# A change to a kernel

A Trainium2 kernel in Tile. Each change is traced through the code before it is run; then its result is given, and at the end why.

## The inputs

From the reference program:

~~~python
D_MODEL = 1024
BATCH = 1
SEQ = 1024
DEPTH = 1
MEM_LEN = 256
D_MIX = D_MODEL
GM_WIDTH = D_MIX // 2
CHUNK = 128
GM_HEAD_DIM = 128
GM_HEADS = GM_WIDTH // GM_HEAD_DIM
SSM_WIDTH = D_MIX // 4
SSM_GROUP = 16
SSM_GROUPS = SSM_WIDTH // SSM_GROUP
SSM_STATE = 64
XA_WIDTH = D_MIX - GM_WIDTH - SSM_WIDTH
XA_HEADS = 4
XA_HEAD_DIM = XA_WIDTH // XA_HEADS
IN_WIDTH = 3 * GM_WIDTH + 2 * SSM_WIDTH + 2 * XA_WIDTH
SPLITS = (GM_WIDTH, 2 * GM_WIDTH, 3 * GM_WIDTH,
          3 * GM_WIDTH + SSM_WIDTH, 3 * GM_WIDTH + 2 * SSM_WIDTH,
          3 * GM_WIDTH + 2 * SSM_WIDTH + XA_WIDTH)
DN_ALPHA = (2 * DEPTH) ** 0.25
DN_BETA = (8 * DEPTH) ** -0.25
LN_EPS = 1e-5
DT_MIN = 0.001
DT_MAX = 0.1
kernel_name = "hybrid_gmlp_s5_memxattn_deepnorm"
_first_inputs = setup_inputs
_narrow_inputs = setup_inputs
~~~

The reference program's inputs, by name, type and shape:

~~~text
x: float32 [1, 1024, 1024]
mem: float32 [1, 256, 1024]
w_in: float32 [1, 1024, 2560]
gm_w_s: float32 [1, 4, 128, 128]
gm_b_s: float32 [1, 4, 128]
gm_ln_g: float32 [1, 4, 128]
gm_ln_b: float32 [1, 4, 128]
ssm_lam_re: float32 [1, 16, 64]
ssm_lam_im: float32 [1, 16, 64]
ssm_log_step: float32 [1, 16]
ssm_b_re: float32 [1, 16, 64, 16]
ssm_b_im: float32 [1, 16, 64, 16]
ssm_c_re: float32 [1, 16, 16, 64]
ssm_c_im: float32 [1, 16, 16, 64]
ssm_d: float32 [1, 256]
glu_w: float32 [1, 256, 256]
glu_b: float32 [1, 256]
xa_w_k: float32 [1, 1024, 256]
xa_w_v: float32 [1, 1024, 256]
w_out: float32 [1, 1024, 1024]
ln_g: float32 [1, 1024]
ln_b: float32 [1, 1024]
~~~

## The kernel

This version passes the check below. Parts that the changes do not touch are left out, as marked.

~~~python
import math
from contextlib import ExitStack
import concourse.bass as bass
import concourse.tile as tile
from concourse import mybir
from concourse.masks import make_identity
from concourse._compat import with_exitstack
F32 = mybir.dt.float32
F32R = mybir.dt.float32r
BF16 = mybir.dt.bfloat16
I32 = mybir.dt.int32
AF = mybir.ActivationFunctionType
ALU = mybir.AluOpType
AX = mybir.AxisListType
PSUM = bass.MemoryType.PSUM
P = 128
KT = 8
SEQ = 1024
ALPHA = 2.0 ** 0.25
LN_EPS = 1e-5
MAGIC = 1.5 * 2.0 ** 23
GRID = 1.5 * 2.0 ** 11
# ... lines 23 to 26 left out
TWO_PI = 6.283185005187988
PI_LO = 3.141592502593994
FL_E = 2.71828174591064453125
LN_FIX = 1.0 - math.log(FL_E)
@with_exitstack
def trunk_kernel(ctx, tc, xT, x, w_gq, w_kv, memT, w_fm, w_v, w_o,
# ... lines 33 to 35 left out
    V, S, G, T = nc.vector, nc.scalar, nc.gpsimd, nc.tensor
    EN = mybir.EngineType
# ... lines 38 to 40 left out
    def ordered(kind):
        order_st.close()
        if sets[kind]:
            order_st.enter_context(tc.manual_schedule(engines=set(sets[kind])))
    ordered("a")
    def mul(eng, o, a, b):
        eng.tensor_tensor(o, a, b, op=ALU.mult)
    def add(eng, o, a, b):
        eng.tensor_tensor(o, a, b, op=ALU.add)
    def sub(eng, o, a, b):
        eng.tensor_tensor(o, a, b, op=ALU.subtract)
    def split(hi, lo, src):
        S.copy(hi, src)
        sub(V, lo, src, hi.bitcast(F32))
    def open_pool(name, bufs=1, side="left", space=None):
        st = ExitStack()
        kw = dict(name=name, bufs=bufs)
        if space is not None:
            kw["space"] = space
        else:
            kw["side"] = side
        return st, st.enter_context(tc.tile_pool(**kw))
    dram_st, dpool = open_pool("xd", space=bass.MemoryType.DRAM)
    const_st, const = open_pool("const")
    stream_st, stream = open_pool("stream")
    xT_st, xpool = open_pool("xpool")
    base_st, base = open_pool("base", side="right")
# ... lines 68 to 72 left out
    def zbank(name):
        return psz.tile([P, 512], F32, tag="z", name=name)
    def ubank(name):
        return psu.tile([P, 512], F32, tag="u", name=name)
    LAG0, MEMLAG, SP0, MEM0 = 6.0, 5.0, 6.0, 11.0
    NRAW, NPC, NXR, NWARM = 4, 6, 4, 28
# ... lines 79 to 81 left out
    def launch(gen, spacing=0.0):
        pending.append((gen, spacing))
    def spawn(gen, lag=0.0):
        active.append([now[0] + lag, gen])
    def advance():
        while pending and gate[0] <= now[0]:
            gen, spacing = pending.pop(0)
            gate[0] = max(gate[0], now[0] - 4.0) + spacing
            active.append([now[0], gen])
        for job in list(active):
            if job[0] <= now[0]:
                lag = next(job[1], None)
                if lag is None:
                    active.remove(job)
                else:
                    job[0] = now[0] + lag
    def tick(cost):
        now[0] += cost
        advance()
    def drain():
        while active or pending:
            advance()
            now[0] += 0.5
    def load(src, name, shape=(P, 512), pool=None, tag="raw", bufs=NRAW):
        raw = (pool or stream).tile(list(shape), F32, tag=tag, bufs=bufs, name=f"r_{name}")
        nc.sync.dma_start(out=raw, in_=src)
        return raw
    def piece(src, name):
        raw = load(src, name)
        hi = stream.tile([P, 512], F32R, tag="hi", bufs=NPC, name=f"h_{name}")
        lo = stream.tile([P, 512], F32R, tag="lo", bufs=NPC, name=f"l_{name}")
        split(hi, lo, raw)
        return hi, lo
    def mm3(ps, sh, sl, mh, ml, start, stop, chk=False):
        kw = dict(skip_group_check=True) if chk else {}
        T.matmul(ps, lhsT=sh, rhs=mh, start=start, stop=False, **kw)
        T.matmul(ps, lhsT=sh, rhs=ml, start=False, stop=False, **kw)
        T.matmul(ps, lhsT=sl, rhs=mh, start=False, stop=stop, **kw)
    def mm3x2(ps, wh, wl, kt, first, last, skip=()):
        kw = [dict(skip_group_check=True) if h in skip else {} for h in range(2)]
        for h in range(2):
            T.matmul(ps[h], lhsT=wh, rhs=xh[:, kt, half[h]], start=first, stop=False, **kw[h])
            T.matmul(ps[h], lhsT=wh, rhs=xl[:, kt, half[h]], start=False, stop=False, **kw[h])
        for h in range(2):
            T.matmul(ps[h], lhsT=wl, rhs=xh[:, kt, half[h]], start=False, stop=last, **kw[h])
    xh = xpool.tile([P, KT, SEQ], F32R, name="xh")
    xl = xpool.tile([P, KT, SEQ], F32R, name="xl")
    X = base.tile([P, 16, P], F32, tag="zb", name="X")
    yx = base.tile([P, 2, SEQ], F32, tag="yx", name="yx")
    yb = base.tile([P, 2, SEQ], F32, tag="yb", name="yb")
    tok = [slice(t * P, t * P + P) for t in range(8)]
    half = [slice(0, 512), slice(512, 1024)]
    class Unit:
        def __init__(self, name, src, count, run, ahead=8):
            self.name, self.src, self.count, self.run = name, src, count, run
            self.ahead = ahead
            self.pcs = []
        def fetch(self, upto=8):
            while len(self.pcs) < min(self.count, upto):
                i = len(self.pcs)
                self.pcs.append(piece(self.src(i), f"{self.name}_{i}"))
    def run_units(units, after):
        for i, u in enumerate(units):
            u.fetch(u.ahead)
            u.run(u, units[i + 1] if i + 1 < len(units) else after)
    def fm(idx, name, evac, done=None):
        def run(u, nxt):
            ps = [zbank(f"z{name}{h}") for h in range(2)]
# ... lines 150 to 161 left out
        return Unit(name, lambda i: w_fm[:, idx, i], 2, run)
    def vu(h, evac, done):
        def run(u, nxt):
            ps = [zbank(f"zv{h}{t}") for t in range(4)]
            def mm(t, kt):
                ts = slice((4 * h + t) * P, (4 * h + t) * P + P)
                mm3(ps[t], xh[:, kt, ts], xl[:, kt, ts], *u.pcs[kt], kt == 0, kt == KT - 1)
# ... lines 169 to 184 left out
    def silu_to(dst, f):
        return lambda h, ps: S.activation(dst[:, f, half[h]], ps, AF.Silu)
    def raw_to(dst, f):
        return lambda h, ps: S.copy(dst[:, f, half[h]], ps)
    dummy = const.tile([P, 2], F32, name="dummy")
    V.memset(dummy, 0.0)
    def table(func):
        S.activation(dummy[:, 1:2], dummy[:, 0:1], func)
    warm = const.tile([P, P], BF16, name="warm")
# ... lines 194 to 197 left out
    qs = kvq.tile([P, 4, SEQ], F32R, name="qs")
    ident = const.tile([P, P], F32, name="ident")
    make_identity(nc, ident)
    nhalf = const.tile([P, 16], F32, name="nhalf")
    G.memset(nhalf, -0.5)
    kh = kvq.tile([P, 4, 256], F32R, name="kh")
    kl = kvq.tile([P, 4, 256], F32R, name="kl")
    vs = kvq.tile([P, 2, 4, P], F32R, name="vs")
    def q_evac():
        for f in range(2):
            for h in range(2):
                for hh in range(2):
                    src = qps[f][h][hh * 64:hh * 64 + 64]
                    S.activation(qs[0:64, 2 * f + hh, half[h]], src, AF.Copy, scale=0.125)
                for hh in range(2):
                    src = qps[f][h][hh * 64:hh * 64 + 64]
                    V.scalar_tensor_tensor(qs[64:128, 2 * f + hh, half[h]], src, 0.125,
                                           qs[0:64, 2 * f + hh, half[h]].bitcast(F32),
                                           op0=ALU.mult, op1=ALU.subtract)
    mh = mpool.tile([P, KT, 256], F32R, name="mh")
    ml = mpool.tile([P, KT, 256], F32R, name="ml")
    class KV:
        ahead = 2
        def __init__(self):
            self.pcs = []
        def fetch(self, upto=8):
            while len(self.pcs) < min(upto, 2):
                self.one()
        def mem_all(self):
            for kp in range(4):
                raw = load(memT[:, kp], f"m{kp}")
                split(mh[:, 2 * kp:2 * kp + 2].rearrange("p k m -> p (k m)"),
                      ml[:, 2 * kp:2 * kp + 2].rearrange("p k m -> p (k m)"), raw)
                yield MEMLAG
        def one(self):
            kp = len(self.pcs)
            self.pcs.append((piece(w_kv[:, 0, kp], f"wk{kp}"), piece(w_kv[:, 1, kp], f"wv{kp}")))
# ... lines 235 to 266 left out
    def xb_evac(f):
        def ev(h, ps):
            S.copy(zT[:, f, :, 64 * h:64 * h + 64], ps.rearrange("p (c s) -> p s c", s=8))
        return ev
    xd = dpool.tile([2 * P, 8, P], F32, name="xd")
    def xb_shuffle(f):
        def done():
            nc.sync.dma_start(out=xd[f * P:f * P + P], in_=zT[:, f])
            if f == 1:
                for s in range(8):
                    nc.sync.dma_start(out=X[16 * (7 - s):16 * (8 - s)],
                                      in_=xd[:, s].rearrange("(g c) k -> c g k", c=16))
        return done
    xb = [fm(10 + f, f"xb{f}", xb_evac(f), xb_shuffle(f)) for f in range(2)]
    wT = const.tile([P, 4, P], F32, name="wT")
    gmg = const.tile([P, 4], F32, name="gmg")
    glub = const.tile([P, 2], F32, name="glub")
    gluw = const.tile([P, 2, 256], F32, name="gluw")
    tbias = const.tile([P, 4, P], F32, name="tbias")
    B1 = const.tile([P, 16, 16], F32, name="B1")
    B2 = const.tile([P, 16, 16], F32, name="B2")
    Cc1 = const.tile([P, 16, 16], F32, name="Cc1")
    Cc2 = const.tile([P, 16, 16], F32, name="Cc2")
    wr = const.tile([P, 16, 9], F32, name="wr")
    wi = const.tile([P, 16, 9], F32, name="wi")
    Fr = const.tile([P, 16, 8], F32, name="Fr")
    Fi = const.tile([P, 16, 8], F32, name="Fi")
    sn = const.tile([P, 16, 33], F32, name="sn")
    cn = const.tile([P, 16, 33], F32, name="cn")
    r8 = const.tile([P, 16], F32, name="r8")
    ddiag = const.tile([16, 16, 16], F32, name="ddiag")
    def ssm_params():
        spt = tp.tile([P, 3, 16], F32, name="spt")
        nc.sync.dma_start(out=spt, in_=sp)
        lre, lim, lst = spt[:, 0], spt[:, 1], spt[:, 2]
        dk = tp.tile([16, 256], F32, name="dk")
        nc.sync.dma_start(out=dk, in_=dsk)
        for t, src in ((B1, b1), (B2, b2), (Cc1, c1), (Cc2, c2)):
            nc.sync.dma_start(out=t, in_=src)
        yield LAG0
        n33i = tp.tile([P, 33], I32, name="n33i")
        n33 = tp.tile([P, 33], F32, name="n33")
# ... lines 309 to 312 left out
        et = tp.tile([P, 2, 16], F32, name="et")
# ... lines 314 to 317 left out
        def t16(name):
            return tp.tile([P, 16], F32, name=name)
# ... lines 320 to 341 left out
        EE = tp.tile([P, 2, 16], F32, name="EE")
        rr = tp.tile([P, 2, 16], F32, name="rr")
        cc = tp.tile([P, 2, 16], F32, name="cc")
        mul(V, EE[:, 0], lre, step)
        V.tensor_scalar(EE[:, 1], EE[:, 0], 8.0, None, op0=ALU.mult)
        G.tensor_tensor(rr, et, EE, op=ALU.pow)
        th, tl = t16("th"), t16("tl")
        thh = tp.tile([P, 16], F32R, name="thh")
        mul(V, th, lim, step)
        V.tensor_copy(thh, th)
        hf = thh.bitcast(F32)
        sub(V, tl, th, hf)
        p1, qq, sm, fh, fl = t16("p1"), t16("qq"), t16("sm"), t16("fh"), t16("fl")
        V.tensor_scalar(p1, hf, C1, None, op0=ALU.mult)
        V.tensor_scalar(qq, p1, MAGIC, MAGIC, op0=ALU.add, op1=ALU.subtract)
        sub(V, p1, p1, qq)
        V.tensor_scalar(sm, tl, C2, None, op0=ALU.mult)
        V.scalar_tensor_tensor(sm, hf, C3, sm, op0=ALU.mult, op1=ALU.add)
        V.scalar_tensor_tensor(sm, tl, C1, sm, op0=ALU.mult, op1=ALU.add)
# ... lines 361 to 364 left out
        ang = tp.tile([P, 16, 33], F32, name="ang")
        an2 = tp.tile([P, 16, 33], F32, name="an2")
# ... lines 367 to 376 left out
        S.activation(sn, ang, AF.Sin, scale=TWO_PI)
        S.activation(an2, ang, AF.Sin, scale=PI_LO)
# ... lines 379 to 385 left out
        rp = tp.tile([P, 16, 9], F32, name="rp")
# ... lines 387 to 393 left out
        yield 2.0
        V.tensor_scalar(d1, wr[:, :, 1], 1.0, None, op0=ALU.subtract)
        mul(V, fr, d1, a)
        mul(V, d2, wi[:, :, 1], b)
# ... lines 398 to 404 left out
        t8 = tp.tile(sh8, F32, name="t8")
# ... lines 406 to 414 left out
    kv = KV()
    spawn(ssm_params(), SP0)
    spawn(kv.mem_all(), MEM0)
    fps = [[ubank(f"gx{f}{h}") for h in range(2)] for f in range(2)]
    qps = [[zbank(f"q{f}{h}") for h in range(2)] for f in range(2)]
    fps += qps
    cuts = ((0, 256), (256, 512))
    def stage(kt):
        if kt == 0:
            ws, xs = [], []
            for i, (a, b) in enumerate(cuts):
                ws.append(load(w_gq[:, kt, a:b], f"wgq0{i}", shape=(P, 256)))
                if i == 0:
                    xs = [load(xT[:, kt, c:d], f"x0{c}", shape=(P, 256), pool=mpool, tag="xraw",
                               bufs=NXR) for c, d in cuts]
                    r1 = load(xT[:, kt, half[1]], "x01")
            wt = []
            for i, raw in enumerate(ws):
                wh = stream.tile([P, 256], F32R, tag="hi", bufs=NPC, name=f"h_wgq0{i}")
                wl = stream.tile([P, 256], F32R, tag="lo", bufs=NPC, name=f"l_wgq0{i}")
                V.tensor_copy(wh, raw)
                if i == 0:
                    for r, (c, d) in zip(xs, cuts):
                        S.copy(xh[:, 0, c:d], r)
                sub(V, wl, raw, wh.bitcast(F32))
                if i == 0:
                    for r, (c, d) in zip(xs, cuts):
                        sub(V, xl[:, 0, c:d], r, xh[:, 0, c:d].bitcast(F32))
                    S.copy(xh[:, 0, half[1]], r1)
                else:
                    sub(V, xl[:, 0, half[1]], r1, xh[:, 0, half[1]].bitcast(F32))
                wt += [(wh[:, 0:P], wl[:, 0:P]), (wh[:, P:256], wl[:, P:256])]
        else:
            wh, wl = piece(w_gq[:, kt], f"wgq{kt}")
            for h in range(2):
                split(xh[:, kt, half[h]], xl[:, kt, half[h]],
                      load(xT[:, kt, half[h]], f"x{kt}{h}", pool=mpool, tag="xraw", bufs=NXR))
            wt = [(wh[:, tok[f]], wl[:, tok[f]]) for f in range(4)]
        return wt
    def first_half(wt):
        def mm(f, w, x, a, b, start=False):
            T.matmul(fps[f][0][:, a:b], lhsT=wt[f][w], rhs=(xh, xl)[x][:, 0, a:b], start=start,
                     stop=False, skip_group_check=True)
        for w, x in ((0, 0), (1, 0), (0, 1)):
            for m, (a, b) in enumerate(cuts):
                mm(0, w, x, a, b, w + x + m == 0)
        for w, x in ((0, 0), (0, 1), (1, 0)):
            mm(1, w, x, 0, 512, w + x == 0)
    wts = [stage(0)]
    for kt in range(KT):
        wt = wts[kt]
        if kt < KT - 1:
            wts.append(stage(kt + 1))
        if kt == KT - 1:
            kv.fetch(1)
        for f in range(4):
            wh, wl = wt[f]
            if kt == 0 and f < 2:
                if f == 0:
                    first_half(wt)
                mm3(fps[f][1], wh, wl, xh[:, 0, half[1]], xl[:, 0, half[1]], True, False)
            else:
                mm3x2(fps[f], wh, wl, kt, kt == 0, kt == KT - 1,
                      skip=(0,) if f < 2 else ())
            if kt == KT - 1 and f < 2:
                for h in range(2):
                    S.activation(yx[:, f, half[h]], fps[f][h], AF.Silu)
        if kt < KT - 1:
            tick(5.2)
    kv.fetch(2)
    q_evac()
    table(AF.Exp)
    ordered("p")
    tick(5.2)
    run_units([kv], xb[0])
    drain()
    tmp_st.close()
    mem_st.close()
    ordered("p")
    att_st, att = open_pool("att", side="right")
    pts = {}
    last_att = [None]
    def s_unit(lt, hp):
        ps = ubank(f"s{lt}{hp}")
        for hh in range(2):
            qt = qs[:, 2 * hp + hh, tok[lt]]
            pv = ps[:, hh * 256:hh * 256 + 256]
            T.matmul(pv, lhsT=qt, rhs=kh[:, 2 * hp + hh], start=hh == 0, stop=False,
                     skip_group_check=True)
            T.matmul(pv, lhsT=qt, rhs=kl[:, 2 * hp + hh], start=False, stop=hh == 1,
                     skip_group_check=True)
        now[0] += 0.43
        ps3 = ps.rearrange("p (h m) -> p h m", h=2)
        nm = att.tile([P, 2], F32, tag="nm", bufs=3, name=f"nm{lt}{hp}")
        V.tensor_reduce(nm, ps3, axis=AX.X, op=ALU.max, negate=True)
        pr = att.tile([P, 2, 256], F32, tag="pr", bufs=3, name=f"pr{lt}{hp}")
        rs = att.tile([P, 2], F32, tag="rs", bufs=3, name=f"rs{lt}{hp}")
        for h in range(2):
            S.activation(pr[:, h], ps3[:, h], AF.Exp, bias=nm[:, h:h + 1], scale=1.0,
                         accum_out=rs[:, h:h + 1])
        yield 2.5
        ri = att.tile([P, 2], F32, tag="ri", bufs=3, name=f"ri{lt}{hp}")
        V.reciprocal(ri, rs)
        for h in range(2):
            V.tensor_scalar(pr[:, h], pr[:, h], ri[:, h:h + 1], None, op0=ALU.mult)
        yield 1.3
        tp = ubank(f"pt{lt}{hp}")
        for h in range(2):
            for m in range(2):
                T.transpose(tp[:, (h * 2 + m) * P:(h * 2 + m) * P + P],
                            pr[:, h, m * P:m * P + P], ident)
        now[0] += 0.43
        lq, lr = lt // 2, lt % 2
        if lr == 0:
            pts[(lq, hp)] = (att.tile([P, 4, 256], F32R, tag="pth", bufs=2, name=f"pth{lq}{hp}"),
                             att.tile([P, 4, 256], F32R, tag="ptl", bufs=2, name=f"ptl{lq}{hp}"))
        ph, pl = pts[(lq, hp)]
        tp3 = tp.rearrange("p (a l) -> p a l", a=4)
        S.copy(ph[:, :, tok[lr]], tp3)
        sub(V, pl[:, :, tok[lr]], tp3, ph[:, :, tok[lr]].bitcast(F32))
        if lr == 1:
            yield 3.8
            ps = ubank(f"av{lq}{hp}")
            for h in range(2):
                for m in range(2):
                    for n, pp in enumerate((ph, pl)):
                        T.matmul(ps[:, h * 256:h * 256 + 256], lhsT=vs[:, m, 2 * hp + h],
                                 rhs=pp[:, h * 2 + m], start=h + m + n == 0,
                                 stop=h + m + n == 3, skip_group_check=True)
            now[0] += 0.87
            cs = slice(lq * 256, lq * 256 + 256)
            ot = att.tile([P, 256], F32, tag="ot", bufs=2, name=f"ot{lq}{hp}")
            for h in range(2):
                last_att[0] = S.copy(ot[h * 64:h * 64 + 64], ps[64:128, h * 256:h * 256 + 256])
            for h in range(2):
                add(V, ot[h * 64:h * 64 + 64], ps[0:64, h * 256:h * 256 + 256],
                    ot[h * 64:h * 64 + 64])
            mul(V, yx[:, hp, cs], yx[:, hp, cs], ot)
    def token_bias():
        for t, src in ((wT, gm_wT), (gmg, gm_g), (glub, glu_b), (gluw, glu_w)):
            nc.sync.dma_start(out=t, in_=src)
        G.affine_select(out=wT, in_=wT, compare_op=ALU.is_ge, fill=0.0, base=0,
                        pattern=[[0, 4], [1, P]], channel_multiplier=-1)
        lnb = att.tile([P, 4], F32, name="lnb")
        nc.sync.dma_start(out=lnb, in_=gm_lnb)
        bs = att.tile([P, 4, P], F32, name="bs")
        nc.sync.dma_start(out=bs, in_=gm_bs)
        ones = att.tile([P, P], F32, name="ones")
        G.memset(ones, 1.0)
        yield 8.0
        tb = ubank("tb")
        T.matmul(tb, lhsT=ones, rhs=wT.rearrange("p h t -> p (h t)"), start=True, stop=True)
        now[0] += 0.85
        for h in range(4):
            V.scalar_tensor_tensor(tbias[:, h], tb[:, tok[h]], lnb[:, h:h + 1], bs[:, h],
                                   op0=ALU.mult, op1=ALU.add)
    quarter = {n: w_o[:, c, 4 * k:4 * k + 4] for n, c, k in
               (("a11", 0, 0), ("a12", 0, 1), ("a21", 1, 0), ("a22", 1, 1))}
    wsum = {n: dpool.tile([P, 4, 512], F32, name=f"ws_{n}") for n in ("s1", "s2", "s3", "s4")}
    def weight_sums(after):
        def copy(n, src):
            nc.sync.dma_start(out=wsum[n][0:1, 0, 0:8], in_=after)
            nc.sync.dma_start(out=wsum[n], in_=src)
        def plus(n, src):
            G.dma_start(out=wsum[n], in_=src, accum_op=ALU.add, max_dma_last_dim=8192)
        copy("s1", quarter["a21"])
        yield 9.0
        copy("s2", quarter["a11"])
        plus("s1", quarter["a22"])
        yield 9.0
        copy("s4", quarter["a12"])
        plus("s2", wsum["s1"])
        yield 9.0
        copy("s3", quarter["a21"])
        plus("s4", wsum["s2"])
        yield 9.0
        plus("s3", quarter["a11"])
    spawn(token_bias())
    gate[0] = now[0] + 4.0
    for hp in range(2):
        for lt in range(8):
            launch(s_unit(lt, hp), spacing=2.9)
    yt, nv = {}, {}
    gb0 = fm(0, "gb0", raw_to(yb, 0))
    gb1 = fm(1, "gb1", raw_to(yb, 1))
    v_units = [vu(h, lambda t, ps, h=h: v_evac(h, t, ps), lambda h=h: v_done(h)) for h in range(2)]
    run_units([*xb, gb0, gb1], v_units[0])
    drain()
# ... lines 603 to 606 left out
    ya = yap.tile([P, 4, SEQ], F32, name="ya")
    gm_st, gm = open_pool("gm", side="right")
    ssm_st, ss = open_pool("ss", side="right")
    NG = 4
    SH = [P, NG, 8, 16]
    Mt = [ss.tile([P, 8, NG * 16], F32, name=f"M{i}") for i in range(2)]
    for t in Mt:
        G.memset(t, 0.0)
    yT = ss.tile([P, 2, SEQ], F32, name="yT")
    def ssm_batch(bi):
        gs = slice(bi * NG, bi * NG + NG)
        def tl(name, shape=None, tag=None, bufs=1):
            return ss.tile(shape or [P, NG, P], F32, tag=tag or name, bufs=bufs, name=f"{name}{bi}")
        def v4(t):
            return t.rearrange("p g (a b) -> p g a b", b=16)
# ... lines 622 to 642 left out
        for g in range(NG):
            T.transpose(pps[:, tok[g]], L[:, g], ident)
        PP = tl("PP")
        S.copy(PP, pps.rearrange("p (g q) -> p g q", g=NG))
        kps = ubank(f"kp{bi}")
        g8 = bi // 2 * 8
        c8 = Cc1[:, g8:g8 + 8].rearrange("p g c -> p (g c)")
        for g in range(NG):
            T.matmul(kps[:, tok[g]], lhsT=L[:, g], rhs=c8, start=(g == 0), stop=(g == NG - 1),
                     skip_group_check=True)
        K = tl("K", [P, NG * 16], bufs=2)
# ... lines 654 to 657 left out
        M = Mt[bi % 2]
        for s in range(8):
            nc.sync.dma_start(out=M[16 * (7 - s):P, s], in_=K[0:16 * (s + 1)])
        now[0] += 1.2
        yield 5.0
# ... lines 663 to 669 left out
        for g in range(NG):
            T.matmul(ups[:, tok[g]], lhsT=PP[:, g], rhs=Xg[:, g], start=(g == 0),
                     stop=(g == NG - 1), skip_group_check=True)
        now[0] += 0.9
        v, t2, ju = tl("v"), tl("t2"), tl("ju", tag="PP")
        u3 = ups.rearrange("p (g c) -> p g c", g=NG)
        S.copy(ju[0:64], u3[64:128])
        S.activation(ju[64:128], u3[0:64], AF.Copy, scale=-1.0)
        mul(V, v, C, u3)
# ... lines 679 to 685 left out
        jg, H = tl("jg", tag="PP"), tl("H", tag="v")
        V.tensor_scalar(jg[0:64], t2[64:128], -1.0, None, op0=ALU.mult)
        V.tensor_copy(jg[64:128], t2[0:64])
        yield 2.0
# ... lines 690 to 693 left out
        yield 6.0
        yps = ubank(f"yp{bi}")
        for g in range(NG):
            T.matmul(yps[:, tok[g]], lhsT=Xg[:, g], rhs=M[:, :, g * 16:g * 16 + 16],
                     start=(g == 0), stop=False, skip_group_check=True)
            T.matmul(yps[:, tok[g]], lhsT=H[:, g], rhs=Q1[:, g], start=False,
                     stop=(g == NG - 1), skip_group_check=True)
        now[0] += 1.7
        if bi % 2 == 0:
            yt[bi // 2] = ss.tile([P, 8, P], F32, tag="ytok", name=f"ytok{bi // 2}")
# ... lines 704 to 706 left out
        if bi % 2 == 1:
            yield 2.5
            ft = bi // 2
            for sq in range(2):
                ps = ubank(f"yt{ft}{sq}")
                for s in range(4):
                    T.transpose(ps[:, tok[s]], yt[ft][:, sq * 4 + s], ident)
                dst = yT[:, ft].rearrange("p (c s) -> p s c", s=8)[:, sq * 4:sq * 4 + 4]
                V.tensor_copy(dst, ps.rearrange("p (s c) -> p s c", s=4))
            now[0] += 0.9
    def glu_all():
        def part(tag, name):
            return ss.tile([P, 512], F32R, tag=tag, name=name)
        gw = part("L", "gwh"), part("t0", "gwl")
        split(gw[0], gw[1], gluw.rearrange("p k f -> p (k f)"))
        yts = {}
        tags = iter(("xs", "C", "S", "t1", "PP", "Q1", "v", "t2"))
        for h in range(2):
            for k in range(2):
                yts[h, k] = part(next(tags), f"yth{h}{k}"), part(next(tags), f"ytl{h}{k}")
                split(yts[h, k][0], yts[h, k][1], yT[:, k, half[h]])
            yield 2.0
        for h in range(2):
            for f in range(2):
# ... lines 731 to 735 left out
                sg = gm.tile([P, 512], F32, tag="sg", bufs=2, name=f"sgl{f}{h}")
# ... lines 737 to 741 left out
    def last_batch():
        yield from ssm_batch(3)
        yield 2.0
        yield from glu_all()
    def gb_silu():
        for f in range(2):
            for h in range(2):
                with tc.issue_after(last_att[0].ins):
                    S.activation(yb[:, f, half[h]], yb[:, f, half[h]], AF.Silu)
                yield 2.0
    gate[0] = now[0]
    for bi in range(3):
        launch(ssm_batch(bi), spacing=26.0)
    launch(last_batch())
    spawn(gb_silu(), 3.0)
    stt = {}
    def v_evac(th, t, ps):
        if t == 0:
            nv[th] = gm.tile([P, 4, 512], F32, tag="nv", name=f"nv{th}")
            stt[th] = (gm.tile([P, 16, 6], F32, tag="stt", name=f"stt{th}"),
                       gm.tile([P, 16, 2], F32, tag="mv", name=f"mv{th}"),
                       gm.tile([P, 16], F32, tag="rsv", name=f"rsv{th}"))
        v = nv[th]
        st, mv, _ = stt[th]
        S.activation(v[:, t], ps, AF.Gelu_apprx_tanh)
        for i in range(4 * t, 4 * t + 4):
            V.bn_stats(st[:, i], v[:, t, tok[i % 4]])
        for i in range(4 * t, 4 * t + 4):
            V.bn_aggr(mv[:, i], st[:, i])
    def v_done(th):
        spawn(mix_all(th))
    def mix_all(th):
        v = nv[th]
        _, mv, rs = stt[th]
        V.tensor_scalar(rs, mv[:, :, 1], LN_EPS, None, op0=ALU.add)
        G.tensor_tensor(rs, rs, nhalf, op=ALU.pow)
        yield 5.0
        for hd in range(4):
            for c in range(4):
                i = c * 4 + hd
                sl = v[:, c, tok[hd]]
                V.tensor_scalar(sl, sl, mv[:, i, 0:1], rs[:, i:i + 1], op0=ALU.subtract,
                                op1=ALU.mult)
            yield 1.0
        yield 4.0
        for hd in range(4):
            while hd not in have_u:
                yield 1.0
            ps = ubank(f"mx{hd}{th}")
            for c in range(4):
                T.matmul(ps[:, tok[c]], lhsT=v[:, c, tok[hd]], rhs=wT[:, hd],
                         start=(c == 0), stop=(c == 3), skip_group_check=True)
            now[0] += 0.85
            mt = gm.tile([P, 4, P], F32, tag="mt", bufs=2, name=f"mt{hd}{th}")
            V.scalar_tensor_tensor(mt, ps.rearrange("p (c t) -> p c t", c=4),
                                   gmg[:, hd:hd + 1],
                                   tbias[:, hd].unsqueeze(1).to_broadcast([P, 4, P]),
                                   op0=ALU.mult, op1=ALU.add)
            mul(V, ya[:, hd, half[th]], ya[:, hd, half[th]], mt.rearrange("p c t -> p (c t)"))
            if (hd, th) == (0, 1):
                spawn(weight_sums(ya[0:1, 0, 512:520]))
            yield 2.0
    have_u, have_y = set(), set()
    def u_evac(hd):
        def ev(h, ps):
            S.activation(ya[:, hd, half[h]], ps, AF.Gelu_apprx_tanh)
            if h == 1:
                have_u.add(hd)
        return ev
    def ga_evac(hd):
        def ev(h, ps):
            sg = gm.tile([P, 512], F32, tag="sg", bufs=2, name=f"sg{hd}{h}")
            S.activation(sg, ps, AF.Silu)
            mul(V, ya[:, hd, half[h]], ya[:, hd, half[h]], sg)
            if h == 1:
                have_y.add(hd)
        return ev
    us = [fm(2 + i, f"u{i}", u_evac(i)) for i in range(4)]
# ... lines 820 to 824 left out
    yp1_st, yp1 = open_pool("yp1", side="right")
    h1, h2 = half
    def src1(k):
        return (yx if k < 2 else yb)[:, k % 2]
    ops = {}
    def block(n, k, pool, tag):
        t = [pool.tile([P, 512], F32R, tag=f"{tag}{x}", bufs=8 if tag == "y1" else 7, name=f"{n}{x}{k}") for x in "hl"]
        ops[n, k] = t
        return t
    def ysplit(n, k, src, pool, tag):
        split(*block(n, k, pool, tag), src)
    def early_split():
        for k in range(4):
            ysplit("B11", k, src1(k)[:, h1], yp1, "y1")
            yield 2.0
        for k in range(4):
            t = gm.tile([P, 512], F32, tag="mt", bufs=2, name=f"T1f{k}")
            sub(V, t, src1(k)[:, h1], src1(k)[:, h2])
            ysplit("T1", k, t, yp1, "y1")
            yield 3.0
        for k in range(3):
            while k not in have_y:
                yield 1.0
            differences(k)
            yield 2.0
    def differences(k):
        b12, b11 = src1(k)[:, h2], src1(k)[:, h1]
        sub(V, b12, ya[:, k, h2], b12)
        V.scalar_tensor_tensor(b11, b11, -1.0, b12, op0=ALU.mult, op1=ALU.subtract)
    class Weights:
        def __init__(self, names):
            self.at = [(n, k) for n in names for k in range(4)]
            self.raws, self.pcs = [], []
        def src(self, i):
            n, k = self.at[i]
            return (wsum[n] if n in wsum else quarter[n])[:, k]
        def fetch(self, upto=8, ahead=3):
            n = len(self.at)
            while len(self.raws) < min(n, upto + ahead) and len(self.raws) < len(self.pcs) + NRAW:
                i = len(self.raws)
                self.raws.append(load(self.src(i), f"wo{i}"))
            while len(self.pcs) < min(n, upto):
                i = len(self.pcs)
                while len(self.raws) <= i:
                    self.raws.append(load(self.src(len(self.raws)), f"wo{len(self.raws)}"))
                if i in (20, 21):
                    hi, lo = (yp.tile([P, 512], F32R, name=f"{x}_wo{i}") for x in "hl")
                elif i >= 24:
                    if i == 24:
                        self.late = [base.tile([P, 4, 512], F32R, tag=x, name=f"{x}_wo")
                                     for x in ("yx", "yb")]
                    hi, lo = (t[:, i - 24] for t in self.late)
                else:
                    hi, lo = (stream.tile([P, 512], F32R, tag=x, bufs=NPC, name=f"{x[0]}_wo{i}")
                              for x in ("hi", "lo"))
                if 8 <= i < 16:
                    S.copy(hi, self.raws[i])
                    S.activation(lo, hi.bitcast(F32), AF.Copy, scale=-1.0)
                    G.dma_start(out=lo, in_=self.src(i), accum_op=ALU.add)
                else:
                    split(hi, lo, self.raws[i])
                self.pcs.append((hi, lo))
    spawn(early_split())
    wo = Weights(("a11", "s1", "s2", "s4", "s3", "a22", "a12"))
    run_units([gs_[2], gs_[3]], wo)
    drain()
    xT_st.close()
    ordered("a")
    yp_st, yp = open_pool("yp")
    res = yp.tile([P, 8, 1024], F32, name="res")
    lnp = base.tile([P, 2, 1024], F32, tag="zb", name="lnp")
    lng, lnb2 = lnp[:, 0], lnp[:, 1]
    stat = gm.tile([P, 64], F32, tag="nv", name="stat")
# ... lines 898 to 900 left out
    bmv = stat[:, 58:60]
    def at(t):
        return t - 4 if t >= 4 else t + 4
    def means(t0, n):
        i = slice(at(t0), at(t0) + n)
        V.tensor_tensor(nmean[:, i], sums[:, i, 0], sums[:, i, 1], op=ALU.add)
        V.tensor_scalar(nmean[:, i], nmean[:, i], -1.0 / 1024, None, op0=ALU.mult)
        for t in range(t0, t0 + n):
            junk = gm.tile([P, 1024], BF16, tag="mt", bufs=2, name=f"junk{t}")
            i1 = slice(at(t), at(t) + 1)
            S.activation(junk, res[:, t], AF.Square, bias=nmean[:, i1], scale=1.0,
                         accum_out=ssq[:, i1])
    def deviations(t0, n):
        i = slice(at(t0), at(t0) + n)
        V.tensor_scalar(rsd[:, i], ssq[:, i], 1.0 / 1024, LN_EPS, op0=ALU.mult, op1=ALU.add)
        G.tensor_tensor(rsd[:, i], rsd[:, i], nhalf[:, 0:n], op=ALU.pow)
    def centre(t):
        V.scalar_tensor_tensor(res[:, t], res[:, t], nmean[:, at(t):at(t) + 1], lng,
                               op0=ALU.add, op1=ALU.mult)
    def finish(t, cuts=None):
        rs = rsd[:, at(t):at(t) + 1]
        ot = res[:, t]
        if cuts is None:
            S.activation(ot, ot, AF.Copy, scale=rs)
            G.dma_start(out=ot, in_=lnb2, accum_op=ALU.add)
            nc.sync.dma_start(out=out[tok[t]], in_=ot)
            return
        for a, b in zip(cuts, cuts[1:]):
            V.scalar_tensor_tensor(ot[:, a:b], ot[:, a:b], rs, lnb2[:, a:b], op0=ALU.mult,
                                   op1=ALU.add)
            nc.sync.dma_start(out=out[tok[t], a:b], in_=ot[:, a:b])
    def first(t, c, ps, sign, total=False):
        r = res[:, t, half[c]]
        kw = dict(accum_out=sums[:, at(t), c:c + 1]) if total else {}
        V.scalar_tensor_tensor(r, r, ALPHA, ps, op0=ALU.mult,
                               op1=ALU.add if sign > 0 else ALU.subtract, **kw)
    def more(t, c, ps, sign, total=False, cols=(0, 512)):
        a, b = cols
        r = res[:, t, 512 * c + a:512 * c + b]
        kw = dict(accum_out=sums[:, at(t), c:c + 1]) if total else {}
        V.scalar_tensor_tensor(r, ps[:, a:b], float(sign), r, op0=ALU.mult, op1=ALU.add, **kw)
    ub = [ubank(f"o1{j}") for j in range(4)]
    zb = [zbank(f"o5{j}") for j in range(4)]
    def yprep():
        differences(3)
        for k in range(4):
            ysplit("T2", k, src1(k)[:, h1], yp, "y2")
            yield 2.0
        for k in range(3):
            ysplit("B22", k, ya[:, k, h2], yp, "y2")
            yield 2.0
        yield 2.0
        for k in range(4):
            ysplit("T3", k, src1(k)[:, h2], yp1, "y1")
            yield 2.0
        yield 3.0
        ysplit("B22", 3, ya[:, 3, h2], yp, "y2")
        yield 2.0
        for k in range(4):
            t4 = src1(k)[:, h1]
            V.scalar_tensor_tensor(t4, t4, -1.0, ya[:, k, h1], op0=ALU.mult, op1=ALU.subtract)
            ysplit("T4", k, t4, yp1, "y1")
            yield 2.0
        for k in range(4):
            ysplit("B21", k, ya[:, k, h1], yp, "y2")
            yield 2.0
    def omm(ps, n, k, w, j, start, stop, cols=(0, 512)):
        wh, wl = wo.pcs[w]
        a, b = cols
        yh, yl = ops[n, k]
        mm3(ps[:, a:b], yh[:, tok[j]], yl[:, tok[j]], wh[:, a:b], wl[:, a:b], start, stop, chk=True)
    def product(p, n, ps, start, done):
        for k in range(4):
            wo.fetch(4 * p + k + 5 if p < 3 or k < 3 else 22)
            for j in range(4):
                omm(ps[j], n, k, 4 * p + k, j, start and k == 0, k == 3)
                if k == 3:
                    done(j)
                tick(0.68)
    def xload(t, c):
        nc.sync.dma_start(out=res[:, t:t + 4, half[c]],
                          in_=x[t * P:(t + 4) * P, half[c]].rearrange("(t p) c -> p t c", p=P))
    def xloads():
        xload(0, 0)
        yield 5.0
        xload(4, 1)
        yield 10.0
        xload(4, 0)
        yield 15.0
        xload(0, 1)
        yield 8.0
        nc.sync.dma_start(out=lnp, in_=ln_gb)
    spawn(xloads())
    spawn(yprep())
    product(0, "B11", ub, True, lambda j: first(j, 0, ub[j], 1))
    product(1, "T1", zb, True, lambda j: first(4 + j, 1, zb[j], -1))
    product(2, "T2", ub, False, lambda j: first(4 + j, 0, ub[j], 1))
    product(3, "B22", zb, False, lambda j: more(4 + j, 0, zb[j], 1, True))
    drain()
    wo.fetch(24)
    z2 = [zbank(f"o2{j}") for j in range(4)]
    def p7(j):
        for k in range(4):
            omm(ub[j], "T3", k, 16 + k, j, False, k == 3)
    def p7_done(j):
        more(4 + j, 1, ub[j], -1, True)
        if j == 0:
            wo.fetch(28)
        means(4 + j, 1)
    def p4(j):
        for k in range(4):
            omm(ub[j], "T4", k, 20 + k, j, False, k == 3)
    def p2(j, ps, cols=(0, 512)):
        for k in range(4):
            omm(ps, "B21", k, 24 + k, j, k == 0, k == 3, cols)
    def p2_done(j):
        more(j, 0, z2[j], 1, True)
        means(j, 1)
    p7(0)
    wo.fetch(26)
    p7_done(0)
    p7(1)
    p7_done(1)
    deviations(4, 1)
    centre(4)
    for j in range(3):
        p4(j)
        first(j, 1, ub[j], -1, True)
        if j:
            deviations(5 + j, 1)
            centre(5 + j)
            finish(j - 1, (0, 1024))
        else:
            deviations(5, 1)
            centre(5)
        p2(j, z2[j])
        p2_done(j)
        if j < 2:
            if j == 0:
                finish(4)
            p7(j + 2)
            p7_done(j + 2)
            deviations(j, 1)
            centre(j)
            finish(5 + j)
        else:
            finish(7)
    p4(3)
    first(3, 1, ub[3], -1)
    V.bn_stats(bst[:, 0], res[:, 3, half[1]])
    deviations(2, 1)
    centre(2)
    finish(2)
    halves = [z2[3], ubank("o2last")]
    for c, cols in enumerate(((0, 256), (256, 512))):
        p2(3, halves[c], cols)
        more(3, 0, halves[c], 1, False, cols)
        V.bn_stats(bst[:, 1 + c], res[:, 3, cols[0]:cols[1]])
    V.bn_aggr(bmv, bst.rearrange("p c s -> p (c s)"))
    V.tensor_scalar(rsd[:, at(3):at(3) + 1], bmv[:, 1:2], LN_EPS, None, op0=ALU.add)
    G.tensor_tensor(rsd[:, at(3):at(3) + 1], rsd[:, at(3):at(3) + 1], nhalf[:, 0:1], op=ALU.pow)
    V.scalar_tensor_tensor(res[:, 3], res[:, 3], bmv[:, 0:1], lng, op0=ALU.subtract, op1=ALU.mult)
    finish(3, (0, 480, 832, 1024))
    order_st.close()
    for st in (yp1_st, gm_st, yap_st, base_st, yp_st, stream_st, const_st, psu_st, psz_st, dram_st):
        st.close()
_OUTS = [((SEQ, 1024), "float32")]
def _layout(np, x, mem, w_in, gm_w_s, gm_b_s, gm_ln_g, gm_ln_b, ssm_lam_re, ssm_lam_im,
# ... lines 1069 to 1072 left out
    def kpart(a):
        return a.reshape(KT, P, a.shape[1]).transpose(1, 0, 2)
    def cols(a):
        return kpart(a).reshape(P, 4, 2 * a.shape[1])
    def fm(off, n):
        return [kpart(w[:, off + i * P:off + (i + 1) * P]).reshape(P, 2, 512) for i in range(n)]
    def both(a):
        return np.concatenate([a, a], axis=0)
    wo = w_out[0].reshape(KT, P, 1024)[[6, 7, 4, 5, 0, 1, 2, 3]].reshape(1024, 1024)
    bre, bim = (a[0].transpose(1, 0, 2) for a in (ssm_b_re, ssm_b_im))
    cre, cim = (a[0].transpose(2, 0, 1) for a in (ssm_c_re, ssm_c_im))
    lst = np.broadcast_to(ssm_log_step[0][None], (P, 16))
    return dict(
        xT=kpart(x2.T),
# ... lines 1087 to 1091 left out
        w_v=kpart(w[:, 512:1024]),
        w_o=kpart(wo).reshape(P, KT, 2, 512).transpose(0, 2, 1, 3),
        gm_wT=gm_w_s[0].transpose(2, 0, 1),
        gm_bs=np.broadcast_to(gm_b_s[0][None], (P, 4, P)),
        gm_g=gm_ln_g[0].T,
        gm_lnb=gm_ln_b[0].T,
# ... lines 1098 to 1101 left out
        c2=np.concatenate([cim, cre], axis=0),
        dsk=np.broadcast_to(ssm_d[0][None], (16, 256)),
        glu_w=glu_w[0].reshape(2, P, 256).transpose(1, 0, 2),
        glu_b=glu_b[0].reshape(2, P).T,
        ln_gb=np.broadcast_to(np.stack([ln_g[0], ln_b[0]])[None], (P, 2, 1024)),
    )
def kernel(**inputs):
# ... lines 1109 to 1116 left out
    for name, a in laid.items():
        a = _np.ascontiguousarray(a)
        arrays[f"in_{name}_dram"] = a
        args.append(nc.dram_tensor(f"in_{name}_dram", a.shape, _mybir.dt.from_np(a.dtype),
                                   kind="ExternalInput").ap())
    for i, (shape, dtype) in enumerate(_OUTS):
        dt = _mybir.dt.from_np(_np.dtype(dtype))
        args.append(nc.dram_tensor(f"out_{i}_dram", shape, dt, kind="ExternalOutput").ap())
# ... lines 1125 to 1129 left out
~~~

## The check

Each version is built for the chip and then run in the instruction-level simulator with its race detector on. The run must end, and the outputs must be finite and agree with the reference within bounds. A version can fail by a data race, a semaphore race, a deadlock, NaN or inf, wrong values, a read of memory that it has not written, or a refusal by the build. The simulator fills memory that was never written with NaN and refuses most reads of bytes that still belong to an earlier tile. Tile gives a tile its slot at its first write; tiles of one tag take their slots in the order in which the code first writes them, while other ready work may be reordered; a deadlock over slots is found when the kernel is built.

## Change 1, to the kernel above

~~~diff
--- before.py
+++ after.py
@@ -493,7 +493,7 @@
     ordered("p")
     att_st, att = open_pool("att", side="right")
     pts = {}
-    last_att = [None]
+    last_att, last_ot = [None], []
     def s_unit(lt, hp):
         ps = ubank(f"s{lt}{hp}")
         for hh in range(2):
@@ -550,6 +550,7 @@
                 add(V, ot[h * 64:h * 64 + 64], ps[0:64, h * 256:h * 256 + 256],
                     ot[h * 64:h * 64 + 64])
             mul(V, yx[:, hp, cs], yx[:, hp, cs], ot)
+            last_ot.append(ot[0:1, 0:8])
     def token_bias():
         for t, src in ((wT, gm_wT), (gmg, gm_g), (glub, glu_b), (gluw, glu_w)):
             nc.sync.dma_start(out=t, in_=src)
@@ -571,25 +572,31 @@
     quarter = {n: w_o[:, c, 4 * k:4 * k + 4] for n, c, k in
                (("a11", 0, 0), ("a12", 0, 1), ("a21", 1, 0), ("a22", 1, 1))}
     wsum = {n: dpool.tile([P, 4, 512], F32, name=f"ws_{n}") for n in ("s1", "s2", "s3", "s4")}
-    def weight_sums(after):
-        def copy(n, src):
-            nc.sync.dma_start(out=wsum[n][0:1, 0, 0:8], in_=after)
-            nc.sync.dma_start(out=wsum[n], in_=src)
-        def plus(n, src):
-            G.dma_start(out=wsum[n], in_=src, accum_op=ALU.add, max_dma_last_dim=8192)
-        copy("s1", quarter["a21"])
-        yield 9.0
-        copy("s2", quarter["a11"])
-        plus("s1", quarter["a22"])
-        yield 9.0
-        copy("s4", quarter["a12"])
-        plus("s2", wsum["s1"])
-        yield 9.0
-        copy("s3", quarter["a21"])
-        plus("s4", wsum["s2"])
-        yield 9.0
-        plus("s3", quarter["a11"])
+    def sum_copy(n, src, behind):
+        nc.sync.dma_start(out=wsum[n][0:1, 0, 0:8], in_=behind)
+        nc.sync.dma_start(out=wsum[n], in_=src)
+    def sum_add(n, src):
+        G.dma_start(out=wsum[n], in_=src, accum_op=ALU.add, max_dma_last_dim=8192)
+    def weight_sums_a():
+        while not last_ot:
+            yield 1.0
+        sum_copy("s1", quarter["a21"], last_ot[-1])
+        yield 14.0
+        sum_copy("s2", quarter["a11"], last_ot[-1])
+        yield 8.0
+        sum_add("s1", quarter["a22"])
+        sum_copy("s4", quarter["a12"], last_ot[-1])
+        yield 14.0
+        sum_copy("s3", quarter["a21"], last_ot[-1])
+    def weight_sums_b():
+        yield 4.0
+        sum_add("s2", wsum["s1"])
+        yield 25.0
+        sum_add("s4", wsum["s2"])
+        yield 25.0
+        sum_add("s3", quarter["a11"])
     spawn(token_bias())
+    spawn(weight_sums_a())
     gate[0] = now[0] + 4.0
     for hp in range(2):
         for lt in range(8):
@@ -754,6 +761,7 @@
         launch(ssm_batch(bi), spacing=26.0)
     launch(last_batch())
     spawn(gb_silu(), 3.0)
+    spawn(weight_sums_b())
     stt = {}
     def v_evac(th, t, ps):
         if t == 0:
@@ -798,8 +806,6 @@
                                    tbias[:, hd].unsqueeze(1).to_broadcast([P, 4, P]),
                                    op0=ALU.mult, op1=ALU.add)
             mul(V, ya[:, hd, half[th]], ya[:, hd, half[th]], mt.rearrange("p c t -> p (c t)"))
-            if (hd, th) == (0, 1):
-                spawn(weight_sums(ya[0:1, 0, 512:520]))
             yield 2.0
     have_u, have_y = set(), set()
     def u_evac(hd):
@@ -854,19 +860,21 @@
     class Weights:
         def __init__(self, names):
             self.at = [(n, k) for n in names for k in range(4)]
-            self.raws, self.pcs = [], []
+            self.order = [*range(14), 14, 24, 15, 25, 16, 26, 17, 27, 18, 20, 19, 21, 22, 23]
+            self.raws, self.done, self.pcs = [], 0, {}
         def src(self, i):
             n, k = self.at[i]
             return (wsum[n] if n in wsum else quarter[n])[:, k]
+        def raw(self, n):
+            while len(self.raws) < min(n, len(self.order), self.done + NRAW):
+                i = self.order[len(self.raws)]
+                self.raws.append(load(self.src(i), f"wo{i}"))
         def fetch(self, upto=8, ahead=3):
-            n = len(self.at)
-            while len(self.raws) < min(n, upto + ahead) and len(self.raws) < len(self.pcs) + NRAW:
-                i = len(self.raws)
-                self.raws.append(load(self.src(i), f"wo{i}"))
-            while len(self.pcs) < min(n, upto):
-                i = len(self.pcs)
-                while len(self.raws) <= i:
-                    self.raws.append(load(self.src(len(self.raws)), f"wo{len(self.raws)}"))
+            upto = min(upto, len(self.order))
+            self.raw(upto + ahead)
+            while self.done < upto:
+                self.raw(self.done + 1)
+                i, raw = self.order[self.done], self.raws[self.done]
                 if i in (20, 21):
                     hi, lo = (yp.tile([P, 512], F32R, name=f"{x}_wo{i}") for x in "hl")
                 elif i >= 24:
@@ -877,13 +885,15 @@
                 else:
                     hi, lo = (stream.tile([P, 512], F32R, tag=x, bufs=NPC, name=f"{x[0]}_wo{i}")
                               for x in ("hi", "lo"))
-                if 8 <= i < 16:
-                    S.copy(hi, self.raws[i])
+                if 10 <= i < 16:
+                    S.copy(hi, raw)
                     S.activation(lo, hi.bitcast(F32), AF.Copy, scale=-1.0)
                     G.dma_start(out=lo, in_=self.src(i), accum_op=ALU.add)
                 else:
-                    split(hi, lo, self.raws[i])
-                self.pcs.append((hi, lo))
+                    split(hi, lo, raw)
+                self.pcs[i] = hi, lo
+                self.done += 1
+                self.raw(upto + ahead)
     spawn(early_split())
     wo = Weights(("a11", "s1", "s2", "s4", "s3", "a22", "a12"))
     run_units([gs_[2], gs_[3]], wo)
@@ -917,13 +927,13 @@
     def centre(t):
         V.scalar_tensor_tensor(res[:, t], res[:, t], nmean[:, at(t):at(t) + 1], lng,
                                op0=ALU.add, op1=ALU.mult)
-    def finish(t, cuts=None):
+    def finish(t, cuts=None, queue=nc.sync):
         rs = rsd[:, at(t):at(t) + 1]
         ot = res[:, t]
         if cuts is None:
             S.activation(ot, ot, AF.Copy, scale=rs)
             G.dma_start(out=ot, in_=lnb2, accum_op=ALU.add)
-            nc.sync.dma_start(out=out[tok[t]], in_=ot)
+            queue.dma_start(out=out[tok[t]], in_=ot)
             return
         for a, b in zip(cuts, cuts[1:]):
             V.scalar_tensor_tensor(ot[:, a:b], ot[:, a:b], rs, lnb2[:, a:b], op0=ALU.mult,
@@ -945,25 +955,24 @@
         differences(3)
         for k in range(4):
             ysplit("T2", k, src1(k)[:, h1], yp, "y2")
-            yield 2.0
+            yield 1.5
         for k in range(3):
             ysplit("B22", k, ya[:, k, h2], yp, "y2")
-            yield 2.0
-        yield 2.0
+            yield 1.5
         for k in range(4):
             ysplit("T3", k, src1(k)[:, h2], yp1, "y1")
-            yield 2.0
-        yield 3.0
-        ysplit("B22", 3, ya[:, 3, h2], yp, "y2")
-        yield 2.0
+            yield 1.5
         for k in range(4):
             t4 = src1(k)[:, h1]
             V.scalar_tensor_tensor(t4, t4, -1.0, ya[:, k, h1], op0=ALU.mult, op1=ALU.subtract)
             ysplit("T4", k, t4, yp1, "y1")
             yield 2.0
+        yield 0.5
+        ysplit("B22", 3, ya[:, 3, h2], yp, "y2")
+        yield 2.5
         for k in range(4):
             ysplit("B21", k, ya[:, k, h1], yp, "y2")
-            yield 2.0
+            yield 2.7
     def omm(ps, n, k, w, j, start, stop, cols=(0, 512)):
         wh, wl = wo.pcs[w]
         a, b = cols
@@ -971,7 +980,8 @@
         mm3(ps[:, a:b], yh[:, tok[j]], yl[:, tok[j]], wh[:, a:b], wl[:, a:b], start, stop, chk=True)
     def product(p, n, ps, start, done):
         for k in range(4):
-            wo.fetch(4 * p + k + 5 if p < 3 or k < 3 else 22)
+            i = 4 * p + k
+            wo.fetch(i + 5 if i < 10 else (15, 17, 19, 21, 24, 26)[i - 10] if i < 16 else 27)
             for j in range(4):
                 omm(ps[j], n, k, 4 * p + k, j, start and k == 0, k == 3)
                 if k == 3:
@@ -997,15 +1007,13 @@
     product(2, "T2", ub, False, lambda j: first(4 + j, 0, ub[j], 1))
     product(3, "B22", zb, False, lambda j: more(4 + j, 0, zb[j], 1, True))
     drain()
-    wo.fetch(24)
+    wo.fetch(27)
     z2 = [zbank(f"o2{j}") for j in range(4)]
     def p7(j):
         for k in range(4):
             omm(ub[j], "T3", k, 16 + k, j, False, k == 3)
     def p7_done(j):
         more(4 + j, 1, ub[j], -1, True)
-        if j == 0:
-            wo.fetch(28)
         means(4 + j, 1)
     def p4(j):
         for k in range(4):
@@ -1017,8 +1025,8 @@
         more(j, 0, z2[j], 1, True)
         means(j, 1)
     p7(0)
-    wo.fetch(26)
     p7_done(0)
+    wo.fetch(28)
     p7(1)
     p7_done(1)
     deviations(4, 1)
@@ -1046,11 +1054,11 @@
         else:
             finish(7)
     p4(3)
+    deviations(2, 1)
+    centre(2)
+    finish(2, None, nc.scalar)
     first(3, 1, ub[3], -1)
     V.bn_stats(bst[:, 0], res[:, 3, half[1]])
-    deviations(2, 1)
-    centre(2)
-    finish(2)
     halves = [z2[3], ubank("o2last")]
     for c, cols in enumerate(((0, 256), (256, 512))):
         p2(3, halves[c], cols)
~~~

### Trace

1. The diff, hunk by hunk.
 - `last_ot` is added, and each odd `s_unit` appends `ot[0:1, 0:8]` (pool `att`, tag `ot`, bufs 2).
 - `weight_sums` becomes `sum_copy`, `sum_add`, `weight_sums_a` and `weight_sums_b` over the DRAM tiles `wsum`. The spawn points move, and the old spawn in `mix_all` goes.
 - `Weights` gets an `order` list, a `done` counter and a dict `pcs`. It touches stream tags `raw` (4), `hi`/`lo` (6), four `yp` tiles and the `base` tags `yx`/`yb`. The DMA-accumulated pieces shrink from 8..15 to 10..15.
 - `finish` gets `queue`.
 - `yprep` has new lags, and `B22` 3 moves after T4 (tags `y1`, 8, and `y2`, 7).
 - `product` has new fetch counts. The later calls become `fetch(27)` and `fetch(28)`.
 - At the end, `deviations(2)`, `centre(2)` and `finish(2)` move up, with the output DMA on `nc.scalar`.

2. `last_ot` as a source. Could `last_ot[-1]` name a tile whose slot has been given away? The `ot` tile is created, written by `S.copy` and `add`, and appended with no yield in between, so `last_ot[-1]` is always the newest `ot`. Its slot is wanted only by the second later `ot`, traced after the reading DMA. The loop `while not last_ot: yield 1.0` prevents an empty index. The `drain()` after `run_units([*xb, gb0, gb1], ...)` runs the generator to its end before the following code. Whether `att` closes in lines 603 to 606 is unseen, but that place is after this drain. Both sides of the small DMA are [1, 8] F32.

3. Values of the sums. In `weight_sums_a`: s1 = a21; s2 = a11; s1 += a22; s4 = a12; s3 = a21. In `weight_sums_b`: s2 += s1; s4 += s2; s3 += a11. Each add follows its own copy, s1 is complete before s2 takes it, and s2 before s4 does. These are the old four values. The Trainium skill's DMA page warns that an accumulate beside another access to the same bytes loses writes unless the earlier completion is awaited. All these accesses go through the tracked tiles `wsum[n]`, so the dependencies follow trace order.

4. Are the adds traced before the loads that read them? The adds of `weight_sums_b` are traced at about 4, 29 and 54 clock units after the spawn, and the three spaced SSM batches alone put 26 between launches. `wo.fetch` first comes from the unit `gs_[3]`. Its call inside `run` is left out; the default is `upto=8`, so raw indices reach at most 10, which are a11, s1 and s2 rows. s1 ended in the earlier drain, and s2 is added at 4 units, before the V units have run. Rows of s4 (12..15) and s3 (16..19) are loaded only in `product`, after the `drain()` that ends `weight_sums_b`.

5. The order list. Positions 0..14 are pieces 0..14. Positions 15..27 are 24, 15, 25, 16, 26, 17, 27, 18, 20, 19, 21, 22, 23. Each of 0..27 appears once. `self.late` is made at 24, ahead of 25, 26 and 27.

6. Raw slots. `raw` stops at `self.done + NRAW`, so raw index done+3 replaces raw done-1, whose split or copy has already been traced. After the last piece of a call at most three raws wait. `run_units` fetches all of `gs_[3]`'s own pieces before its `run`, so no unit load comes in between on this tag.

7. `hi`/`lo` slots, six of each. The stream pieces, in order, are 0..19, 22, 23. For i < 10, `fetch(i+5)` writes up to piece i+4, over piece i-2.
 - i=10, count 15: piece 14 over 8.
 - i=11, count 17: 24, and 15 over 9.
 - i=12, count 19: 25, and 16 over 10.
 - i=13, count 21: 26, and 17 over 11.
 - i=14, count 24: 27, 18 over 12, and 20.
 - i=15, count 26: 19 over 13, and 21.
 - After the drain, count 27: 22 over 14. After `p7(0)`, count 28: 23 over 15.

 Every displaced piece w was read in unit w, already traced. Each piece exists before use: `p7` wants 16..19, `p4` wants 20..23 after `fetch(28)`, and `p2` wants 24..27.

8. The early `late` tiles are the sharper question. Piece 24 takes the slots of `yx` and `yb` through `base.tile(... tag=x ...)`, and its first write is now traced at the start of unit i=11. Would `yprep` still access `src1(k)` after that? That would hold the slot from a ScalarE copy or a VectorE subtract that later work needs. Ticks are 0.68, four per unit, and tick n follows unit (n-1)//4. Lags of 1.5 and 2.0 both cost three ticks (2.04).
 - T2: ticks 1, 4, 7, 10. `B22` 0..2: 13, 16, 19.
 - T3: 22, 25, 28, 31. T4: 34, 37, 40, 43.
 - Tick 46 yields 0.5, so `B22` 3 is at 47. Then 2.5 and 2.7 cost four ticks each: `B21` at 51, 55, 59, 63.

 Unit 11's fetch follows tick 44. The last access to `yx`/`yb` is T4 3 at tick 43, one tick earlier. No generator alive here adds to `now`, since `xloads` and `yprep` only yield. The margins, 0.04 on the lag 2.0 and 0.02 on 2.7, exceed rounding. The slot is therefore released by accessors traced before the write.

9. `y1`/`y2` slots under the new order.
 - T3 k replaces B11 k: product 0 ends at tick 16, T3 begins at 22.
 - T4 k replaces T1 k: product 1 ends at 32, T4 begins at 34.
 - `B22` 3 at 47 replaces T2 0, read up to tick 36. It is needed by unit 15, after tick 60.
 - `B21` 0, 1, 2, 3 at 51, 55, 59, 63 replace T2 1, T2 2, T2 3 and `B22` 0, read up to 40, 44, 48 and 52.

 T4 overwrites the h1 half in place, after T2's splits of that half. T3 reads h2, which T4 leaves alone. No key of `ops` is missing when `omm` asks for it.

10. Pieces 8 and 9 now use `split(hi, lo, raw)`: a ScalarE copy and a VectorE subtract, all SBUF, giving the same hi/lo meaning. Pieces 10..15 still build lo as -hi plus the source, through GpSimd's queue, where the DMA page places accumulation.

11. The tail. Before `finish(2, None, nc.scalar)`, row block 2 has `first(2,1,...)`, `p2_done(2)` and its `means` from the loop at j=2, so all its inputs exist. The scalar queue is a legal HWDGE issuer for a plain SBUF to DRAM copy. It waits for the accumulate DMA into `ot`. Afterwards ScalarE has no further printed compute. `first(3, 1, ub[3], -1)` still precedes `ubank("o2last")`, so every `ub` bank is read before reuse is traced. Dropping `wo.fetch(28)` from `p7_done` is matched by the call just after `p7_done(0)`.

12. Weighing. No slot is taken ahead of a reader of its former tile, no sum is read before its add, and PSUM groups keep their starts and banks. The riskiest new access is the first write of `late` over `yx`/`yb` at unit 11. It is closed by `(15, 17, 19, 21, 24, 26)[i - 10]`, which keeps piece 24 out until after tick 44, while T4 3 falls at tick 43. What remains is the unseen fetch calls in `run` and the engine sets of `ordered`. The forecast is a pass.

Verdict before the run: it passes the check (chance of passing: 88 in 100).

### Result

The version passed the check. It also gave the right result on a Trainium2 chip.

## Why change 1 passed

A near version deadlocked:

~~~text
DeadlockException: Deadlock detected!
Tile r_wo26_3419 (needed by I-3420, InstDMACopy from kernel.py::107) is waiting for a slot of tag 'raw' of pool 'stream' (bufs=4); all of that tag's slots are held by r_wo15_3360, r_wo16_3396, r_wo24_3336, r_wo25_3389.
Tile yb_wo_3399 (needed by I-3401, InstTensorTensor from kernel.py::51) is waiting for a slot of tag 'yb' of pool 'base' (bufs=1); all of that tag's slots are held by yb_92.
If the tiles on a line above must be live at the same time, raise bufs= for their tag or give some of them another tag.
  line 1133, in kernel: with _tile.TileContext(nc, schedule_with_timeline_sim=True) as tc:
~~~

From that version to this one:

~~~diff
--- before.py
+++ after.py
@@ -982,5 +982,5 @@
         for k in range(4):
             i = 4 * p + k
-            wo.fetch(i + 5 if i < 10 else 2 * i - 4)
+            wo.fetch(i + 5 if i < 10 else (15, 17, 19, 21, 24, 26)[i - 10] if i < 16 else 27)
             for j in range(4):
                 omm(ps[j], n, k, 4 * p + k, j, start and k == 0, k == 3)
~~~

The easiest place to break is piece 24, the first write of `late` over `yx` and `yb` (one slot each). In this version it sits at position 15 of `order`, so it is first written when a fetch count reaches 16.

`yprep` still needs `src1(k)` until T4 3, which reads and rewrites `yb` at tick 43. `(15, 17, 19, 21, 24, 26)[i - 10]` gives 15 at i=10 and 17 at i=11, so piece 24 is traced after tick 44. Every accessor of the old tiles is then already traced.

The near version has `2 * i - 4`, which is 16 at i=10. That traces piece 24 after tick 40, with T4 0 to 2 behind it and T4 3 still ahead. The message fits: `yb_wo_3399`, needed by the `InstTensorTensor` I-3401, waits on `yb_92`. `yx` is not listed, since T4 1 at tick 37 was its last use. The message does not name the holder's accessor; it is likely T4 3, a VectorE operation written after that subtract. `r_wo26_3419` waiting on the four `raw` slots is likely the consequence, its predecessors being unsplit.

The rule comes from the message and the code: where `manual_schedule` fixes an engine's order, a one-slot tag must see its old tile's last access on that engine before the new tile's write. The kernel before the change first wrote `late` at `wo.fetch(26)`, after `drain()`.

The trace in hindsight. The forecast was right. Step 8 decided it: it asked whether `yprep` still touches `src1(k)` once `late` is written, and counted T4 3 at tick 43 against the fetch after tick 44. The near version's count of 16 puts that fetch after tick 40 and deadlocks on `yb`, as the step's question foresees. Recounted, the ticks, the order list, the `hi`/`lo` displacements and the `y1`/`y2` reuse agree with the code. Step 4 rests partly on the left-out body of `run`, and step 2 leaves the close of `att` unseen; the pass settles both for this build. The engine sets of `ordered`, which step 12 left open, did not hinder this version.

To carry over. When a prefetch count or order is changed so that a new tile takes a single-slot tag earlier, count the generator's ticks and check that the last access to the old tile is traced before the fetch that first writes the new one.
